# A change to a kernel

A Trainium2 kernel in raw Bass. Each change is traced through the code before it is run; then its result is given, and at the end why.

## The inputs

From the reference program:

~~~python
D_MODEL = 2048
BATCH = 1
SEQ = 512
DEPTH = 1
DEC_BATCH = 8
DEC_SEQ = 8
PAST_LEN = 4096
PAGE_SIZE = 128
N_META = 16
MIX_WIDTH = D_MODEL
GDN_HEAD_DIM = 128
GDN_HEADS = (MIX_WIDTH // 2) // GDN_HEAD_DIM
GDN_KEY_W = GDN_HEADS * GDN_HEAD_DIM
GDN_VAL_W = GDN_HEADS * GDN_HEAD_DIM
HG_HEAD_DIM = 128
HG_EXPAND = 128
HG_HEADS = (MIX_WIDTH - GDN_VAL_W) // HG_HEAD_DIM
HG_KEY_W = HG_HEADS * HG_EXPAND
HG_VAL_W = HG_HEADS * HG_HEAD_DIM
CONV_W = 4
CHUNK = 64
D_FF = 4 * D_MODEL
EPS = 1e-6
SPLIT_SIZES = (GDN_KEY_W, GDN_KEY_W, GDN_VAL_W, GDN_VAL_W, GDN_HEADS, GDN_HEADS,
               HG_KEY_W, HG_KEY_W, HG_VAL_W, HG_VAL_W)
N_IN = 2 * GDN_KEY_W + 2 * GDN_VAL_W + 2 * GDN_HEADS + 2 * HG_KEY_W + 2 * HG_VAL_W
kernel_name = "hymba_gdn_hgrn2_decoder_step"
_drawn_inputs = setup_inputs
def setup_inputs(seed: int = 0) -> dict:
    key = jax.random.key(seed)
    ks = jax.random.split(key, 20)
    f32 = jnp.float32
    nrm = lambda k, shape, s: jax.random.normal(k, shape, f32) * s
    dt = jnp.exp(jax.random.uniform(ks[9], (DEPTH, GDN_HEADS), f32)
                 * (math.log(0.1) - math.log(0.001)) + math.log(0.001))
    return {
        "x_prompt": nrm(ks[0], (BATCH, SEQ, D_MODEL), 1.0),
        "x_sample": nrm(ks[1], (DEC_BATCH, DEC_SEQ, D_MODEL), 1.0),
        "state_gdn_conv": nrm(ks[2], (DEPTH, DEC_BATCH, CONV_W - 1, 3 * GDN_KEY_W), 1.0),
        "state_gdn": nrm(ks[3], (DEPTH, DEC_BATCH, GDN_HEADS, GDN_HEAD_DIM, GDN_HEAD_DIM), 0.1),
        "state_hgrn": nrm(ks[4], (DEPTH, DEC_BATCH, HG_HEADS, HG_EXPAND, HG_HEAD_DIM), 0.5),
        "meta_tokens": nrm(ks[5], (N_META, D_MODEL), 1.0),
        "norm1_w": 1.0 + nrm(ks[6], (DEPTH, D_MODEL), 0.02),
        "w_in": nrm(ks[7], (DEPTH, D_MODEL, N_IN), D_MODEL ** -0.5),
        "conv_w": nrm(ks[8], (DEPTH, CONV_W, 3 * GDN_KEY_W), 0.5),
        "a_log": jnp.log(jax.random.uniform(ks[10], (DEPTH, GDN_HEADS), f32, 1.0, 16.0)),
        "dt_bias": dt + jnp.log(-jnp.expm1(-dt)),
        "gdn_norm_w": 1.0 + nrm(ks[11], (DEPTH, GDN_HEAD_DIM), 0.02),
        "hgrn_lb": nrm(ks[12], (DEPTH, HG_KEY_W), 0.1),
        "hgrn_norm_w": 1.0 + nrm(ks[13], (DEPTH, HG_HEAD_DIM), 0.02),
        "w_out": nrm(ks[14], (DEPTH, MIX_WIDTH, D_MODEL), MIX_WIDTH ** -0.5),
        "norm2_w": 1.0 + nrm(ks[15], (DEPTH, D_MODEL), 0.02),
        "w_up": nrm(ks[16], (DEPTH, D_MODEL, D_FF), D_MODEL ** -0.5),
        "w_down": nrm(ks[17], (DEPTH, D_FF, D_MODEL), D_FF ** -0.5),
        "final_norm_w": 1.0 + nrm(ks[18], (D_MODEL,), 0.02),
    }
def setup_inputs(seed=0):
    import zlib
    import numpy as np
    out = dict(_drawn_inputs(seed))
    spreads = {}
    factors = {'gdn_norm_w': 6.81, 'hgrn_norm_w': 6.804, 'norm2_w': 3.26, 'final_norm_w': 2.834}
    for name, (base, spread) in spreads.items():
        noise = np.random.default_rng([zlib.crc32(name.encode()), seed]).standard_normal(out[name].shape)
        drawn = base * np.exp(spread * noise) if base else spread * noise
        out[name] = __import__('jax').numpy.asarray(drawn.astype(out[name].dtype))
    for name, factor in factors.items():
        out[name] = (out[name] * factor).astype(out[name].dtype)
    return out
~~~

## The kernel

This version passes the check below. Parts that the changes do not touch are left out, as marked.

~~~python
from contextlib import ExitStack
import concourse.bass as bass
from concourse import mybir
F32 = mybir.dt.float32
F32R = mybir.dt.float32r
U8 = mybir.dt.uint8
ALU = mybir.AluOpType
ACT = mybir.ActivationFunctionType
AX = mybir.AxisListType
P = 128
D = 2048
KT = D // P
# ... lines 13 to 18 left out
HEADS = 8
# ... lines 20 to 29 left out
UK = 8
RAW = 4
# ... lines 32 to 36 left out
KP = KT // 2
FORMS = 7
UP_PAIRS = DFF // P // 2
CHUNKS = UP_PAIRS // KP
PAIRS = UP_PAIRS + CHUNKS * KP
BLOCKS = 6
IN_UNITS = 2 + 16 * HEADS
# ... lines 44 to 63 stand in the diff
def form_no(name):
    return F_ORDER.index(name) + 1
def ev_no(p, n):
    return 6 * p + n if p < UP_PAIRS else 6 * UP_PAIRS + FORMS * (p - UP_PAIRS) + n
def ev_end(p):
# ... lines 69 to 74 stand in the diff
FIRST_FORMS = len(F_ORDER) + FORMS
def window(p):
    return [(p - UP_PAIRS + i) % UP_PAIRS for i in range(KP)]
def block_loads(n):
    p = n // 4
# ... lines 80 to 94 left out
class Steps:
    def __init__(self, sem, names):
        self.sem, self.names, self.n = sem, list(names), len(names)
        self.next = 0
        assert len(set(self.names)) == self.n
    def done(self, ins, name):
        assert self.names[self.next % self.n] == name, (self.names[self.next % self.n], name)
        self.next += 1
# ... lines 103 to 105 left out
def spread(stages, first, last):
    n = len(stages)
    return {s: first + (i * (last - first)) // max(n - 1, 1) for i, s in enumerate(stages)}
INV = [b for b in LEVELS if b > 1]
T_STEPS = [f"{s}{b}" for b in INV[:-1] for s in ("p", "tp", "t")]
GDN_STAGES = {"gates": 0, "norms": 14, "rows": 15, "scores": 20, "turn_v": 21, "turn_k": 22, "ws0": 23, "turn_r0": 24,
              **spread(["t1"] + T_STEPS + ["p64", "tp64", "vn0", "st0"]
                       + [f"{s}_{c}" for c in range(1, NW) for s in ("ws", "vn", "st")], 25, 57),
              "out": 61}
HG_STAGES = {"gates": 0, "conv_in": 5, "gates_b": 8, "turn_v": 10, "turn_k": 18, "stw": 20, "diag": 22,
             **spread([f"l{b}" for b in LEVELS] + ["o", "out", "st0"], 24, 58)}
START_PE = ["conv_rows", "vec_rows"] + [f"turn{k}" for k in range(KT)] + ["rstd", "cols"]
START_ACT = ["ln", "exp", "a", "lb", "b_exp", "b_ln", "b_sig", "s_exp", "s_ln", "e_exp"]
START_DVE = ["params", "ssq0"] + [f"x{k}" for k in range(KT)] + ["ssum", "diag", "rstd", "lb0", "lb1", "lb2", "lb3",
             "one_lb", "dt", "clamp", "abs", "soft", "g", "b", "e_arg", "cols"]
GDN_PE = (["conv_in", "conv_out", "norms", "rows", "scores", "turn_v", "turn_k", "ws0", "turn_r0", "t1"] + T_STEPS
          + ["p64", "tp64", "vn0", "o0", "st0"] + [f"{s}_{c}" for c in range(1, NW) for s in ("ws", "vn", "st", "o")]
# ... lines 123 to 131 left out
HG_PE = ["turn_v", "turn_k", "stw", "diag"] + [f"l{b}" for b in LEVELS] + ["o0", "o", "out", "st0"]
HG_ACT = (["exp", "zexp", "ln", "lnlb", "sig", "zln", "zsig", "eb", "kdexp", "vt"] + [f"e{b}" for b in LEVELS]
          + ["o0", "o", "osq", "oln", "oexp"])
LEVEL_DVE = [s for i, b in enumerate(LEVELS[1:]) for s in ([f"a{LEVELS[i]}", f"q{b}", f"kk{b}"] + ([f"arg{2 * b}"] if b < 64 else []))]
HG_DVE = (["clamp", "zclamp", "g", "b", "k0", "k", "kdarg", "kd", "arg1", "vx", "kdt", "q1", "kk1", "arg2", "sc_0"]
          + [f"sc_{c}" for c in range(1, NW)] + ["diag", "qe", "zs"] + LEVEL_DVE + ["a64"]
          + ["y1", "y", "sb_scale", "sb"])
HG_POOL = ["zero"]
def hymba_kernel(nc, io):
    ctx = ExitStack()
    with ctx:
# ... lines 143 to 156 left out
        w_raw = sb("w_raw", [P, RAW, UK, P])
        w_hi = sb("w_hi", [P, 2, UK, P], F32R)
        w_lo = sb("w_lo", [P, 2, UK, P], F32R)
# ... lines 160 to 175 left out
        diag = x_tok[:, 0, 0:NW * P].rearrange("p (a b) -> p a b", a=NW)
# ... lines 177 to 240 left out
        def early_part(m):
            o, step = PART_AT[m]
# ... lines 243 to 253 left out
                x1 = sb("x1", [P, 4, KP, TH], stack=s2)
            w_hi3 = sb("w_hi3", [P, UK, P], F32R, stack=s)
            part = sb("part", [P, 4, TH], stack=s)
# ... lines 257 to 265 left out
        zsq = part[:, :, :].rearrange("p (a b) n -> p a (b n)", a=2)
# ... lines 267 to 286 left out
        def outs(q):
            return main[(OUT_T0 + q) % 2][:, :, 0:TH]
# ... lines 289 to 296 left out
        first_sum = mxf[:, 0:UK * P].rearrange("p (k n) -> p k n", k=UK)
# ... lines 298 to 302 left out
        s_w = [sem(f"weights_loaded{i}") for i in range(RAW)]
        s_hi = sem("weights_hi")
        s_lo = sem("weights_lo")
        s_unit = sem("unit_done")
        s_evac = sem("tile_evacuated")
# ... lines 308 to 325 left out
        s_x1st = [sem(f"x1_stored{i}") for i in range(2)]
# ... lines 327 to 329 left out
        s_tf = sem("token_form_made")
# ... lines 331 to 334 left out
        s_fhi = sem("form_hi")
        s_flo = sem("form_lo")
        s_fraw = [sem(f"form_loaded{i}") for i in range(FORMS)]
        s_step = [sem(f"step_forms_loaded{i}") for i in range(2)]
        s_tc = sem("product_copied")
# ... lines 340 to 345 left out
        s_zq = sem("z_squared")
# ... lines 347 to 352 left out
        s_fin_sum = sem("final_sums")
# ... lines 354 to 363 left out
        dset = Steps(sem("dve_settled"), ["diag"] + [f"l{b}" for b in LEVELS])
# ... lines 365 to 374 left out
        def _(sp):
# ... lines 376 to 381 left out
            def load(src, unit, ring):
                if not isinstance(unit, int) or unit >= RAW:
                    sp.wait_ge(s_lo, unit - RAW + 1)
                sp.dma_start(w_raw[:, ring], src).then_inc(s_w[ring], 16)
            for q in range(4):
                load_x(q)
                if q % 2:
# ... lines 389 to 400 stand in the diff
            def out_load(v):
                m, k0 = (v % EARLY, UK * (v // EARLY)) if v < 2 * EARLY else (v // 2, UK * (v % 2))
# ... lines 403 to 409 stand in the diff
                k0, k1 = MIX_GROUPS[i]
                sp.dma_start(raw[:, k0:k1, 0:NS], mix_dram[:, k0:k1, 0:NS]).then_inc(s_mixin[i], 16)
                sp.dma_start(raw[:, k0:k1, NS:TN], mix_dram[:, k0:k1, T0:N]).then_inc(s_mixin[i], 16)
            def early_residual(m):
# ... lines 414 to 429 left out
            for m in range(2, EARLY):
                early_residual(m)
            sp.wait_ge(s_unit, OUT_U0)
# ... lines 433 to 444 left out
            for i, (k0, k1) in enumerate(((4, 5), (5, KP))):
                for j in range(2):
                    rows = slice(2 * k0 + j, 2 * k1 + j - 1, 2)
                    sp.dma_start(x1_half(j, 0)[:, k0:k1, 0:NS], xT_dram[:, rows, 0:NS]).then_inc(s_xT[i], 16)
                    sp.dma_start(x1_half(j, 0)[:, k0:k1, NS:TH], xT_dram[:, rows, T0:NM + TH]).then_inc(s_xT[i], 16)
                    sp.dma_start(x1_half(j, 1)[:, k0:k1, :], xT_dram[:, rows, NM + TH:N]).then_inc(s_xT[i], 16)
            for v in range(11, 2 * KT):
                out_load(v)
            def load_block(n):
                p, j = n // 4, n % 4
                if n < 4:
                    sp.wait_ge(s_lo, MLP_U0 - 4 + n + 1)
                elif n < BLOCKS:
                    sp.wait_ge(s_flo, form_no("4"))
                else:
# ... lines 460 to 462 left out
                    else:
                        sp.wait_ge(s_lo, unit_of(q, 4 if f == 2 else 6) + 1)
# ... lines 465 to 476 left out
            def load_form(i):
                sp.wait_ge(s_unit, unit_of(UP_PAIRS - 1, i) + 1)
# ... lines 479 to 481 left out
            def load_z(p):
                d = p - UP_PAIRS
                if d < 2:
                    sp.wait_ge(s_ust[0], 16 * (UP_PAIRS // 2))
                    sp.wait_ge(s_x1st[0], 16 * KP)
                    sp.wait_ge(s_x1st[1], 16 * KP)
# ... lines 488 to 490 left out
            for n in range(4 * PAIRS):
                load_block(n)
                p = n // 4 - 1 if n % 4 == 0 else PAIRS - 1 if n == 4 * PAIRS - 1 else 0
                for i in {4 * UP_PAIRS + 2: (0, 1), 4 * UP_PAIRS + 4: (2,)}.get(n, ()):
# ... lines 495 to 497 left out
                for i in {4 * UP_PAIRS + 4: (3, 4), 4 * UP_PAIRS + 5: (5, 6)}.get(n, ()):
                    load_form(i)
            sp.wait_ge(s_unit, unit_of(PAIRS - 1, 1) + 1)
# ... lines 501 to 514 left out
        def _(pool):
            step = [0]
            def built(ins):
                step[0] += 1
                ins.then_inc(s_mask, 1)
                pool.wait_ge(s_mask, step[0])
# ... lines 521 to 666 left out
            for m in range(KT):
                pool.wait_ge(s_evac, OUT_T0 + EARLY + m + 1)
                if m >= 2:
                    pool.wait_ge(s_x1st[m % 2], 16 * (m // 2))
                pool.dma_start(x1_dram[m // 2][:, 2 * (m % 2):2 * (m % 2) + 2, :], x1_tile(m)).then_inc(s_x1st[m % 2], 16)
# ... lines 672 to 680 left out
            def store_z(p):
# ... lines 682 to 684 left out
                else:
                    e = d - KP * (CHUNKS - 1)
                    for r in range(2):
                        pool.wait_ge(s_zq, 2 * e + r + 1)
                        if e == 0 and r == 0:
                            pool.tensor_copy(zacc, zsq[:, 0, :]).then_inc(s_zacc, 1)
                        else:
                            pool.wait_ge(s_zacc, 2 * e + r)
                            pool.tensor_tensor(zacc, zacc, zsq[:, r, :], ALU.add).then_inc(s_zacc, 1)
# ... lines 694 to 725 left out
        def _(pe):
# ... lines 727 to 735 left out
            def unit(u_, ring, tile, tile_no, kx0, first, last_, after=None):
                pe.wait_ge(s_lo, u_ + 1)
                if first and not (isinstance(tile_no, int) and tile_no < 2):
                    pe.wait_ge(s_evac, tile_no - 1)
                for k in range(UK):
                    ins = ktile(mains(tile), ring, k, kx0 + k, first and k == 0, last_ and k == UK - 1)
                    if k == UK - 1:
                        ins.then_inc(s_unit, 1)
                    if after:
                        after(k)
# ... lines 746 to 762 left out
            def start_k(k):
                if k % UK == 0:
                    pe.wait_ge(s_lo, k // UK + 1)
# ... lines 766 to 768 left out
                if k % UK == UK - 1:
                    ins.then_inc(s_unit, 1)
# ... lines 771 to 775 left out
            cdve.wait(pe, "diag", 0)
# ... lines 777 to 800 left out
            def gdn(stage, h, first):
# ... lines 802 to 895 left out
                elif stage == "st0":
# ... lines 897 to 905 left out
                    gpe.done(ins, "st0")
# ... lines 907 to 926 left out
            def hg(stage, h, next_first):
                W = lambda steps, name: steps.wait(pe, name, h)
                if stage == "conv_in":
                    if next_first is not None:
                        conv_in(next_first, False)
                elif stage in ("gates", "gates_b"):
                    pass
                elif stage == "turn_v":
                    gact.wait(pe, "oln", h)
                    hpe.done(turns(0, lambda c: win(hv, c), range(NW)), "turn_v")
                elif stage == "turn_k":
                    W(hdve, "kd")
                    if next_first is not None:
                        gdve.wait(pe, "conv_in", next_first)
                    hpe.done(turns(2, lambda c: win(hkd, c), range(NW)), "turn_k")
# ... lines 942 to 949 left out
                elif stage == "diag":
                    for c in range(NW):
                        ins = mm(mxf[:, 1024 + P * c:1024 + P * c + P], win(hk, c), win(hq, c), start=True, stop=True)
                    hpe.done(ins, "diag")
# ... lines 954 to 974 left out
                elif stage == "st0":
                    for i in range(2):
                        ins = mm(bank(i, 0, 512), hkdt[:, 0, :], hvx[:, 4 * i:4 * i + 4, :], start=True, stop=True)
                    hpe.done(ins, "st0")
# ... lines 979 to 982 left out
            def conv_in(h, first):
                pe.wait_ge(s_hist, h * 16 + 16)
                if not first:
# ... lines 986 to 989 left out
            def mixer_at(stages, run_stage, j):
                def after(k):
                    for st, pos in stages.items():
                        if pos == UK * j + k:
                            run_stage(st)
                return after
            def head(h, first):
                for j in range(16):
                    if j < 8:
                        def run_stage(st):
                            if not first:
                                hg(st, h - 1, h)
                            elif st == "conv_in":
                                conv_in(0, True)
                            elif st == "l1":
                                small_cols()
# ... lines 1006 to 1012 stand in the diff
                head(h, False)
            def out_step(q, v, k, first, last_, unit_end):
                if q in (0, EARLY):
                    pe.wait_ge(s_k_lo, KT + K_ORDER.index(k) + 1)
                u_ = OUT_U0 + v
# ... lines 1018 to 1044 stand in the diff
                out = pbank(p, "abacaba"[i])
                t = p - UP_PAIRS
                for k in ks:
                    if t > 0 and k == KP - 1 and i in (0, 3):
                        pe.wait_ge(s_flo, step_forms(t, i // 3))
                    if p == 0 and i < 3:
                        pe.wait_ge(s_flo, form_no(f"{i}_{k}"))
                    kx = k if t < 0 else window(p)[k] % KP
                    for n, (w, x) in enumerate(((hi_slot(u_), f_hi), (hi_slot(u_), f_lo), (w_lo[:, u_ % 2], f_hi))):
                        ins = mm(out, w[:, k, :], x[:, kx, :], start=i in (0, 1, 3) and k == 0 and n == 0,
                                 stop=k == KP - 1 and n == 2, skip_group_check=True)
                    if k == KP - 1:
                        ins.then_inc(s_unit, 1)
            def product_waits(p, i):
                pe.wait_ge(s_lo, unit_of(p, i) + 1)
                if i == 0:
                    if p < 2:
                        pe.wait_ge(s_evac, OUT_T0 + EARLY + KT - 1 + p)
# ... lines 1063 to 1073 left out
                if p == UP_PAIRS:
                    pe.wait_ge(s_flo, len(F_ORDER) + i + 1)
                if p == 0 and i >= 3:
                    pe.wait_ge(s_flo, form_no({3: "3b", 4: "4", 5: "5b", 6: "6"}[i]))
            product_waits(0, 0)
# ... lines 1079 to 1090 stand in the diff
                        product_waits(p, i)
                        part_product(p, i, range(KP))
            def sums_of(ap, first, last_):
                for c in range(NW):
                    ins = mm(main[1][:, 0, c:c + 1], twin(ap, c), ones[:, 0:1], start=first and c == 0, stop=last_,
                             skip_group_check=True)
                return ins
# ... lines 1098 to 1103 left out
                    rows = xfin[:, m // 2, 2 * j:2 * j + 2, :] if m < KT - 2 else z[:, (PAIRS - 1) % 2, 2 * j:2 * j + 2, :]
                    ins = pe.transpose(dst, twin(rows.rearrange("p a n -> p (a n)"), c, n_), ident[:, :])
                return ins
            pe.wait_ge(s_ev, ev_no(PAIRS - 1, 4))
            pe.wait_ge(s_zacc, 2 * (KP - 1))
# ... lines 1109 to 1118 stand in the diff
                    pe.wait_ge(s_fin, 1)
                    pe.wait_ge(s_ev, ev_end(PAIRS - 1))
                if c >= 2:
                    pe.wait_ge(s_fin_act, c - 1)
# ... lines 1123 to 1125 left out
        def _(act):
            A = act.activation
            def hi(u_, ring):
                if isinstance(u_, int):
                    act.wait_ge(s_w[ring], 16 * (u_ // RAW + 1))
                    if u_ >= 2:
                        act.wait_ge(s_unit, u_ - 1)
                    A(w_hi[:, ring % 2], w_raw[:, ring], ACT.Copy).then_inc(s_hi, 1)
                else:
                    loop, per, base = u_
                    act.wait_ge(s_w[ring], loop * (16 * per // RAW) + 16 * (base // RAW + 1))
                    act.wait_ge(s_unit, loop * per + (base - 1))
                    A(w_hi[:, ring % 2], w_raw[:, ring], ACT.Copy).then_inc(s_hi, 1)
            def hi_at(loop, per, base):
                hi(loop * per + base if isinstance(loop, int) else (loop, per, base), base % RAW)
# ... lines 1141 to 1184 left out
            def gdn(stage, h, first):
                W = lambda steps, name: steps.wait(act, name, h)
                done = gact.done
                if stage == "gates":
                    W(gpe, "conv_out")
                    if not first:
# ... lines 1191 to 1193 left out
                    if not first:
# ... lines 1195 to 1200 left out
                    act.wait_ge(s_evac, h * 8 + 5)
# ... lines 1202 to 1243 left out
                elif stage == "st0":
# ... lines 1245 to 1266 left out
            def hg(stage, h):
                W = lambda steps, name: steps.wait(act, name, h)
                done = hact.done
                if stage == "gates":
                    act.wait_ge(s_evac, h * 8 + 7)
                    done(A(hf[:, :], hf[:, :], ACT.Exp, scale=-1.0), "exp")
                    act.wait_ge(s_evac, h * 8 + 9)
# ... lines 1274 to 1284 left out
                elif stage == "gates_b":
# ... lines 1286 to 1290 left out
                elif stage == "turn_v":
                    W(hpe, "turn_v")
                    done(A(hvt, wins(0), ACT.Copy), "vt")
                    decays(1, h)
                elif stage == "turn_k":
# ... lines 1296 to 1312 left out
            def split_hi(n):
                k = K_ORDER[n]
# ... lines 1315 to 1319 left out
                else:
                    g = [i for i, (k0, k1) in enumerate(MIX_GROUPS) if k0 <= k < k1][0]
                    act.wait_ge(s_mixin[g], 32)
                    A(h_hi[:, k, 0:TN], h_lo[:, k, 0:TN].bitcast(F32), ACT.Copy).then_inc(s_k_hi, 1)
            def head(h, first):
                for j in range(16):
                    hi_at(h, 16, 3 + j)
                    if j < 8:
                        for st, pos in HG_STAGES.items():
                            if pos // UK == j and not first:
                                hg(st, h - 1)
                        if first and j == 1:
                            small()
                    else:
# ... lines 1334 to 1340 stand in the diff
            for h in range(1, HEADS):
                head(h, False)
            hi(OUT_U0 + 1, (OUT_U0 + 1) % RAW)
            for st in HG_STAGES:
                hg(st, HEADS - 1)
                if st in EARLY_AT:
                    u_ = OUT_U0 + EARLY_AT[st] + 2
                    hi(u_, u_ % RAW)
                for n in SPLITS_HI.get(st, ()):
                    split_hi(n)
            def square(m):
                act.wait_ge(s_evac, OUT_T0 + EARLY + m + 1)
# ... lines 1353 to 1355 left out
            def scale(m):
                act.wait_ge(s_x1st[m % 2], 16 * (m // 2 + 1))
                A(x1_tile(m), x1_tile(m), ACT.Copy, scale=norm2_w[:, m:m + 1]).then_inc(s_xs, 1)
            def form_hi(name):
                i, k = int(name[0]), name[1:]
                f_hi = form(i)[0]
                src = {0: x1_half(0, 0), 1: x1_half(0, 0), 3: x1_half(1, 0), 4: x1_half(0, 1), 5: x1_half(1, 1),
                       6: x1_half(0, 0)}.get(i)
                if i < 3:
                    k = int(k[1:])
                    if i:
                        act.wait_ge(s_tf, 4 * k + (1 if i == 1 else 2))
                    else:
                        act.wait_ge(s_xs, 2 * k + 1)
                    A(f_hi[:, k, :], t2[:, :] if i == 2 else src[:, k, :], ACT.Copy).then_inc(s_fhi, 1)
                elif k == "a":
                    act.wait_ge(s_unit, MLP_U0)
                    act.wait_ge(s_xs, KT - 1)
                    A(f_hi[:, 0:KP - 1, :], src[:, 0:KP - 1, :], ACT.Copy).then_inc(s_fhi, 1)
                elif k == "b":
                    act.wait_ge(s_evac, OUT_T0 + EARLY + KT)
                    A(f_hi[:, KP - 1, :], src[:, KP - 1, :], ACT.Copy, scale=norm2_w[:, KT - 1:KT]).then_inc(s_fhi, 1)
                else:
                    act.wait_ge(s_tf, 4 * KP)
                    A(f_hi, src, ACT.Copy).then_inc(s_fhi, 1)
            for v in range(EARLY, 2 * KT):
                hi(OUT_U0 + v, (OUT_U0 + v) % RAW)
                for m in range(KT):
                    at_v = last_unit(EARLY + m) + 2
# ... lines 1385 to 1387 left out
                    if v == at_v + 1:
                        scale(m)
                        if m % 2 == 0:
                            form_hi(f"0_{k}")
                    if v == at_v + 2:
                        form_hi(f"{1 + m % 2}_{k}")
            def mlp_hi(p, i):
                u_ = unit_of(p, i)
                if i in (1, 2, 4, 5):
                    n_ = {1: 1, 2: 2, 4: 3, 5: 4}[i]
                    act.wait_ge(s_ws, 4 * p + n_)
                    src = wblock(4 * p + 2) if i == 4 else sum_slot(p, {1: 1, 2: 2, 5: 3}[i])
                else:
                    n_ = 4 * p + {0: 0, 3: 1, 6: 3}[i]
                    act.wait_ge(s_v[n_ % BLOCKS], block_count(n_))
                    src = wblock(n_)
                if u_ == MLP_U0 + 2:
                    act.wait_ge(s_flo, form_no("3a"))
                else:
                    act.wait_ge(s_unit, u_ - 1 if u_ < MLP_U0 + 2 else u_ - 2)
                A(hi_slot(u_), src, ACT.Copy).then_inc(s_hi, 1)
            def copy_product(p, n):
# ... lines 1410 to 1417 stand in the diff
            def u_square(p, n):
                act.wait_ge(s_ev, ev_no(p, 4 + 2 * n))
                if n == 0:
                    if p == 0:
                        act.wait_ge(s_flo, form_no("6"))
# ... lines 1423 to 1425 left out
            def z_finish(p, r):
# ... lines 1427 to 1431 left out
                A(two(zsq[:, r, :]), rows, ACT.Square).then_inc(s_zq, 1)
                act.wait_ge(s_zq, 2 * e + r + 1)
# ... lines 1434 to 1438 left out
            def step_load(t, group):
# ... lines 1440 to 1445 left out
                else:
# ... lines 1447 to 1449 left out
                    else:
                        act.wait_ge(s_flo, step_forms(t - 1, group))
                act.dma_start(dst, src).then_inc(s_step[group], 16)
            def step_hi(t, group):
# ... lines 1454 to 1457 left out
                act.wait_ge(s_unit, unit_of(UP_PAIRS + t - 1, 6 if group else 2) + 1)
                A(f[:, :, 0, q, :], f[:, :, 1, q, :].bitcast(F32) if t == 1 else stage[:, i0:i1, :], ACT.Copy).then_inc(s_fhi, 1)
            def slot(p, i):
                up = p < UP_PAIRS
                if up and 2 <= i <= 4:
                    copy_product(p, i - 2)
                if i < FORMS - 1:
                    mlp_hi(p, i + 1)
                elif p + 1 < PAIRS:
                    mlp_hi(p + 1, 0)
# ... lines 1468 to 1494 left out
            mlp_hi(0, 0)
            scale(KT - 2)
            form_hi("0_7")
            form_hi("1_7")
# ... lines 1499 to 1518 stand in the diff
            slot(0, 5)
            slot(0, 6)
            for p in range(1, PAIRS):
                for i in range(FORMS):
# ... lines 1523 to 1525 left out
            act.wait_ge(s_fin_sum, 1)
# ... lines 1527 to 1530 left out
            act.wait_ge(s_unit, unit_of(PAIRS, 0))
# ... lines 1532 to 1538 left out
        def _(dve):
            dve.memset(dve_spare[:, :], 0.0)
            TT, TS, STT = dve.tensor_tensor, dve.tensor_scalar, dve.scalar_tensor_tensor
            def lo(u_, ring, base=None):
                dve.wait_ge(s_hi, u_ + 1)
                TT(w_lo[:, ring % 2], w_raw[:, ring], w_hi[:, ring % 2].bitcast(F32), ALU.subtract).then_inc(s_lo, 1)
            def k_lo(src, k, n_, scale=None):
                dve.wait_ge(s_k_hi, n_ + 1)
                if scale is None:
# ... lines 1548 to 1568 left out
            dve.wait_ge(s_unit, 1)
            lo(2, 2)
            cact.wait(dve, "exp", 0)
            cdve.done(TT(diag[:, :, :], ident[:, :].unsqueeze(1).to_broadcast([P, NW, P]),
                         ssum[:, :].unsqueeze(2).to_broadcast([P, NW, P]), ALU.mult), "diag")
# ... lines 1574 to 1582 left out
            def small_start():
# ... lines 1584 to 1592 left out
                dve.wait_ge(s_unit, 2)
                cdve.wait(dve, "rstd", 0)
                TT(halves(bag), mains(0)[0:16], halves(rstd[0:16, :]), ALU.mult).then_inc(s_evac, 1)
                dve.wait_ge(s_rates, 32)
                dve.wait_ge(s_evac, 1)
# ... lines 1598 to 1614 left out
            def evacuate(tile, j, h):
                p = mains(tile)
                if j >= 3:
                    dst = {3: gz, 4: hq, 5: hf, 6: hv, 7: hz}[j]
                    TT(halves(dst[:, :]), p, halves(rstd[:, :]), ALU.mult).then_inc(s_evac, 1)
# ... lines 1620 to 1624 left out
                TT(u[:, j, UP0 + PRE + n1:UW], p[:, 1, :], rstd[:, HALF:N], ALU.mult).then_inc(s_evac, 1)
            def convolve(j, h):
                o = conv[:, j, :]
                for t in range(TAPS):
# ... lines 1629 to 1633 left out
                    if t == 0:
                        dve.wait_ge(s_evac, h * 8 + (2 + j))
# ... lines 1636 to 1644 left out
            def gdn(stage, h, first):
# ... lines 1646 to 1692 left out
                elif stage == "turn_k":
                    W(gpe, "turn_k")
# ... lines 1695 to 1716 left out
                elif stage == "st0":
# ... lines 1718 to 1720 left out
                    W(gpe, "st0")
                    W(gdve, "sb_scale")
                    done(TT(state[:, :, :], state[:, :, :], wins(0, SB), ALU.add), "sb")
                    if not first:
# ... lines 1725 to 1761 left out
            def take_level(i, h):
# ... lines 1763 to 1765 left out
                W(hdve, f"a{LEVELS[i - 1]}" if i else "diag")
# ... lines 1767 to 1776 left out
            def hg(stage, h, nxt):
                W = lambda steps, name: steps.wait(dve, name, h)
                done = hdve.done
                if stage == "conv_in":
                    if nxt is not None:
                        history(nxt)
                elif stage == "gates":
# ... lines 1784 to 1791 left out
                    done(scan(hb, hl), "b")
                    done(TS(hk, hf[:, :], pick(one_lb, h), None, ALU.mult), "k0")
                    W(hdve, "k0")
                    done(TT(hk, hk, heb, ALU.mult), "k")
# ... lines 1796 to 1803 stand in the diff
                    level_arg(0, h)
                elif stage == "turn_v":
                    W(hact, "vt")
                    if nxt is not None:
                        dve.wait_ge(s_gmix, h * 16 + 16)
                    else:
                        dve.wait_ge(s_k_lo, KT + K_ORDER.index(7) + 1)
                    done(TT(hvx, hvt[:, 0:1, :].to_broadcast([P, SB + 1, P]),
                            seq_rows[:, :].unsqueeze(2).to_broadcast([P, SB + 1, P]), ALU.mult), "vx")
                elif stage == "turn_k":
                    W(hpe, "turn_k")
# ... lines 1815 to 1824 left out
                elif stage == "diag":
                    W(hpe, "diag")
                    hpool.wait(dve, "zero", h)
                    settle(dve, dve_spare, dset, "diag", h)
                    done(dve.copy_predicated(ha, imask[:, :, :], wins(2)), "diag")
# ... lines 1830 to 1840 left out
                elif stage == "st0":
# ... lines 1842 to 1844 left out
                    W(hpe, "st0")
# ... lines 1846 to 1859 left out
            def save_last(h):
                dve.wait_ge(s_evac, h * 8 + 4)
# ... lines 1862 to 1868 left out
            def split_lo(n):
                k = K_ORDER[n]
                dve.wait_ge(s_k_hi, KT + n + 1)
                h = h_hi[:, k, 0:TN].bitcast(F32)
                if k in (7, 15):
                    src = go if k == 7 else ho
                    TT(h_lo[:, k, 0:NS], src[:, 0:NS], h[:, 0:NS], ALU.subtract)
                    TT(h_lo[:, k, NS:TN], src[:, T0:N], h[:, NS:TN], ALU.subtract).then_inc(s_k_lo, 1)
                else:
# ... lines 1878 to 1884 stand in the diff
                        dve.wait_ge(s_mask, MASK_STEPS)
                    if j != 5:
                        lo(h * 16 + (3 + j), (3 + j) % RAW)
                    if j < 8:
                        for st, pos in HG_STAGES.items():
                            if pos // UK == j:
                                if st == "l64":
                                    lo(h * 16 + (3 + j), (3 + j) % RAW)
                                if not first:
# ... lines 1894 to 1897 left out
                        if first:
# ... lines 1899 to 1905 left out
                            convolve(j - 4, h)
                        if j == 6:
                            save_last(h)
                    else:
# ... lines 1910 to 1916 stand in the diff
            for h in range(1, HEADS):
                head(h, False)
            dve.wait_ge(s_unit, OUT_U0)
            evacuate(0, 7, HEADS - 1)
            lo(OUT_U0 + 1, (OUT_U0 + 1) % RAW)
            def out_evac(q):
                dve.wait_ge(s_unit, out_done(q))
                if q < EARLY:
                    if q == 0:
                        dve.wait_ge(s_res[0], 96)
                    if q == 2:
                        dve.wait_ge(s_res[1], 48 * (EARLY - 2))
                    TT(early_part(q), outs(q), early_part(q), ALU.add).then_inc(s_evac, 1)
                    return
                m = q - EARLY
                if m == 0:
                    dve.wait_ge(s_evac, OUT_T0 + EARLY)
# ... lines 1934 to 1938 left out
                if m == EARLY:
                    dve.wait_ge(s_xT[0], 96)
                if m == EARLY + 2:
                    dve.wait_ge(s_xT[1], 96)
                TT(x1_tile(m), outs(q), early_part(m) if m < EARLY else x1_tile(m), ALU.add).then_inc(s_evac, 1)
            for st in HG_STAGES:
                hg(st, HEADS - 1, None)
                for n in SPLITS_LO.get(st, ()):
                    split_lo(n)
                if st in EARLY_AT:
                    q = EARLY_AT[st]
                    out_evac(q)
                    lo(OUT_U0 + q + 2, (OUT_U0 + q + 2) % RAW)
            def form_lo(name):
                i, k = int(name[0]), name[1:]
                f_hi, f_lo = form(i)
                f_hi = f_hi.bitcast(F32)
                src = {0: x1_half(0, 0), 1: x1_half(0, 0), 3: x1_half(1, 0), 4: x1_half(0, 1), 5: x1_half(1, 1),
                       6: x1_half(0, 0)}.get(i)
                dve.wait_ge(s_fhi, form_no(name))
                if i < 3:
                    k = int(k[1:])
                    ins = TT(f_lo[:, k, :], t2[:, :] if i == 2 else src[:, k, :], f_hi[:, k, :], ALU.subtract)
                elif k == "a":
                    ins = TT(f_lo[:, 0:KP - 1, :], src[:, 0:KP - 1, :], f_hi[:, 0:KP - 1, :], ALU.subtract)
                elif k == "b":
                    ins = STT(f_lo[:, KP - 1, :], src[:, KP - 1, :], norm2_w[:, KT - 1:KT], f_hi[:, KP - 1, :], ALU.mult,
                              ALU.subtract)
                else:
                    ins = TT(f_lo, src, f_hi, ALU.subtract)
                ins.then_inc(s_flo, 1)
            def token_form(k, n):
# ... lines 1971 to 1973 left out
                if n == 1:
                    dve.wait_ge(s_xs, 2 * k + 1)
                    dve.wait_ge(s_flo, form_no(f"0_{k}"))
                    ins = TT(x11, x12, x11, ALU.subtract)
                elif n == 2:
                    dve.wait_ge(s_evac, OUT_T0 + EARLY + KT) if last_ else dve.wait_ge(s_xs, 2 * k + 2)
                    dve.wait_ge(s_flo, form_no(f"1_{k}"))
# ... lines 1981 to 1983 left out
                else:
                    dve.wait_ge(s_tf, 4 * k + 2)
                    ins = STT(x11, x21, w, t2[:, :], ALU.mult, ALU.subtract) if last_ else TT(x11, x21, t2[:, :], ALU.subtract)
                ins.then_inc(s_tf, 1)
            for v in range(EARLY, 2 * KT):
                for q in range(EARLY + KT - 1):
                    if v == last_unit(q) + 2:
                        out_evac(q)
                lo(OUT_U0 + v, (OUT_U0 + v) % RAW)
                for m in range(KT):
                    at_v = last_unit(EARLY + m) + 2
                    k = m // 2
                    if v == at_v + 1:
                        if m % 2 == 0:
                            form_lo(f"0_{k}")
# ... lines 1999 to 2002 left out
                    if v == at_v + 2:
                        form_lo(f"{1 + m % 2}_{k}")
            def weight_sum(p, n):
                a11, a12, a21, a22 = (wblock(4 * p + j) for j in range(4))
                def loaded(j):
                    dve.wait_ge(s_v[(4 * p + j) % BLOCKS], block_count(4 * p + j))
                if n == 1:
                    loaded(2)
                    loaded(3)
                    if p == 1:
                        dve.wait_ge(s_sqs, KT)
                    if p:
                        dve.wait_ge(s_ws, 4 * p - 2)
                        dve.wait_ge(s_lo, unit_of(p - 1, 1) + 1)
                    ins = TT(sum_slot(p, 1), a21, a22, ALU.add)
                elif n == 2:
                    loaded(0)
                    dve.wait_ge(s_ws, 4 * p + 1)
                    if p:
                        dve.wait_ge(s_lo, unit_of(p - 1, 5) + 1)
                    ins = TT(sum_slot(p, 2), sum_slot(p, 1), a11, ALU.subtract)
                elif n == 3:
                    dve.wait_ge(s_ws, 4 * p + 1)
                    ins = TT(a21, a11, a21, ALU.subtract)
                else:
                    loaded(1)
                    dve.wait_ge(s_ws, 4 * p + 2)
                    dve.wait_ge(s_lo, unit_of(p, 2) + 1)
                    if p == 0:
                        dve.wait_ge(s_n2, 1)
                        dve.wait_ge(s_sqs, KT)
                    ins = TT(sum_slot(p, 3), a12, sum_slot(p, 2), ALU.subtract)
                ins.then_inc(s_ws, 1)
            def mlp_lo(p, i):
                u_ = unit_of(p, i)
                src = (wblock(4 * p + {0: 0, 3: 1, 4: 2, 6: 3}[i]) if i in (0, 3, 4, 6)
                       else sum_slot(p, {1: 1, 2: 2, 5: 3}[i]))
                dve.wait_ge(s_hi, u_ + 1)
                dve.wait_ge(s_unit, u_ - 1)
                TT(w_lo[:, u_ % 2], src, hi_slot(u_).bitcast(F32), ALU.subtract).then_inc(s_lo, 1)
            def take(p, i):
                a, b, c = (pbank(p, n) for n in "abc")
                if p >= UP_PAIRS:
                    o = z[:, p % 2]
                    dve.wait_ge(s_unit, unit_of(p, i) + 1)
# ... lines 2048 to 2056 left out
                dve.wait_ge(s_unit, unit_of(p, i) + 1)
# ... lines 2058 to 2085 left out
            def chunk_lo(i, half):
                f_hi, f_lo = form(i)
                ks = slice(half * (KP // 2), (half + 1) * (KP // 2))
                dve.wait_ge(s_fhi, len(F_ORDER) + i + 1)
                ins = TT(f_lo[:, ks, :], f_lo[:, ks, :].bitcast(F32), f_hi[:, ks, :].bitcast(F32), ALU.subtract)
                if half:
                    ins.then_inc(s_flo, 1)
            def step_lo(t, group):
# ... lines 2094 to 2097 left out
                TT(lo_, lo_.bitcast(F32) if t == 1 else stage[:, 4:8, :] if group else stage[:, 0:3, :],
                   f[:, :, 0, q, :].bitcast(F32), ALU.subtract).then_inc(s_flo, 1)
            def slot(p, i):
# ... lines 2101 to 2104 left out
                mlp_lo(p, i)
                if i == 1:
                    weight_sum(p, 3)
                if i == 3:
                    weight_sum(p, 4)
                if i >= 5 and p + 1 < PAIRS:
                    weight_sum(p + 1, i - 4)
# ... lines 2112 to 2128 left out
            weight_sum(0, 1)
            mlp_lo(0, 0)
            form_lo("0_7")
            token_form(KP - 1, 1)
            form_lo("1_7")
            out_evac(EARLY + KT - 1)
# ... lines 2135 to 2153 stand in the diff
            for p in range(1, PAIRS):
                for i in range(FORMS):
                    slot(p, i)
            take(PAIRS - 1, 5)
            take(PAIRS - 1, 6)
            dve.wait_ge(s_fin, 2)
            dve.wait_ge(s_unit, unit_of(PAIRS, 0))
# ... lines 2161 to 2188 left out
~~~

## The check

Each version is built for the chip and then run in the instruction-level simulator with its race detector on. The run must end, and the outputs must be finite and agree with the reference within bounds. A version can fail by a data race, a semaphore race, a deadlock, NaN or inf, wrong values, a read of memory that it has not written, or a refusal by the build. The simulator fills memory that was never written with NaN and refuses most reads of bytes that still belong to an earlier tile.

## Change 1, to the kernel above

~~~diff
--- before.py
+++ after.py
@@ -44,20 +44,24 @@
 OUT_U0 = IN_UNITS
 OUT_T0 = 1 + 8 * HEADS
 MLP_U0 = OUT_U0 + 2 * KT
-K_ORDER = [0, 1, 2, 3, 7, 4, 5, 6] + list(range(8, KT))
+K_ORDER = list(range(KT))
 MIX_GROUPS = [(0, 4), (4, 7), (8, 12), (12, 15)]
 UB = [0, 1, 2, 4, 5, 6, 7]
 BLOCK_AT = [2, 3, 0, 1, 4, 5]
 LATE_SPLITS = {"l2": (8,), "l4": (9,), "l8": (10,), "l16": (11,), "l32": (12,), "l64": (13,), "o": (14,), "out": (15,)}
-SPLITS_HI = {"gates": (3, 4), "gates_b": (5, 6), "turn_v": (7,), **LATE_SPLITS}
-SPLITS_LO = {"gates": (3,), "gates_b": (5,), "turn_v": (6,), "turn_k": (7,), **LATE_SPLITS}
+SPLITS_HI = {"gates": (7,), **LATE_SPLITS}
+SPLITS_LO = {"gates_b": (7,), **LATE_SPLITS}
 EARLY = 8
-EARLY_AT = {"l1": 0, "l2": 1, "l8": 2, "l32": 3, "o": 4, "out": 5}
-FILL_TO = {"gates": 3, "turn_v": 5, "turn_k": 6, "diag": 12, "l1": 16, "l2": 21, "l4": 26, "l8": 30, "l16": 34, "l32": 38, "l64": 43,
-           "o": 49, "out": 58, "st0": 71}
+EARLY_AT = {"diag": 0, "l1": 1, "l4": 2, "l16": 3, "l32": 4, "o": 5}
+FILL_TO = {"gates": 7, "turn_v": 12, "turn_k": 16, "diag": 19, "l1": 22, "l2": 27, "l4": 32, "l8": 36, "l16": 40, "l32": 45,
+           "l64": 50, "o": 56, "out": 64, "st0": 71}
+OUT_STEPS = ([(0, k) for k in range(KP - 1)] + [(1, k) for k in range(4)] + [(0, KP - 1)] + [(1, k) for k in range(4, KP)]
+             + [(q, k) for q in range(2, EARLY) for k in range(KP)]
+             + [(q, k) for q in range(EARLY, 2 * EARLY) for k in range(KP, KT)]
+             + [(q, k) for q in range(2 * EARLY, EARLY + KT) for k in range(KT)])
 PART_AT = [(0, 288), (11520, 288), (576, 288), (1152, 288), (10592, 288), (12200, 288), (12776, 288), (11168, 2184)]
 F_ORDER = ([f"{i}_{k}" for k in range(KP - 1) for i in range(3)]
-           + ["0_7", "1_7", "3a", "2_7", "3b", "4", "5a", "5b", "6"])
+           + ["0_7", "1_7", "3a", "3b", "2_7", "4", "5a", "5b", "6"])
 VEC_ROWS = 3 * KT + HEADS + 2
 def unit_of(p, i):
     return MLP_U0 + FORMS * p + i
@@ -69,6 +73,8 @@
     return ev_no(p, 6 if p < UP_PAIRS else FORMS)
 def last_unit(q):
     return q if q < 2 * EARLY else 2 * (q - EARLY) + 1
+def unit_order(h, i):
+    return {13: 14, 14: 13}.get(i, i) if h == HEADS - 1 else i
 def out_done(q):
     return OUT_U0 + last_unit(q) + 1
 STEPS = PAIRS - UP_PAIRS
@@ -389,12 +395,13 @@
                     j = q // 2
                     load(w_in[:, UK * j:UK * j + UK, 4 * GK:4 * GK + P], j, j)
             def head(h):
-                for j in range(16):
+                for i in range(16):
+                    j = unit_order(h, i)
                     col = (0 if j < 8 else HG0) + (j % 8) // 2 * GK
                     k0 = UK * (j % 2)
                     src = (w_in[:, k0:k0 + UK, col + h * P:col + h * P + P] if isinstance(h, int)
                            else w_in[:, k0:k0 + UK, bass.ds(h * P + col, P)])
-                    load(src, h * 16 + (2 + j), (2 + j) % RAW)
+                    load(src, h * 16 + (2 + i), (2 + i) % RAW)
             head(0)
             for h in range(1, HEADS):
                 head(h)
@@ -403,7 +410,7 @@
                 load(w_out[:, k0:k0 + UK, m * P:m * P + P], OUT_U0 + v, (OUT_U0 + v) % RAW)
             for v in range(4):
                 out_load(v)
-            sp.wait_ge(s_unit, OUT_U0 - 1)
+            sp.wait_ge(s_unit, OUT_U0 - 2)
             sp.wait_ge(s_gmix, 16 * (HEADS - 1))
             raw = h_lo[:, :, :].bitcast(F32)
             def mix_load(i):
@@ -1006,7 +1013,8 @@
                         after = mixer_at(HG_STAGES, run_stage, j)
                     else:
                         after = mixer_at(GDN_STAGES, lambda st: gdn(st, h, first), j - 8)
-                    unit(h * 16 + (2 + j), j % 2, 1 + j // 2, h * 8 + (1 + j // 2), UK * (j % 2), j % 2 == 0, j % 2 == 1,
+                    t = unit_order(h, j)
+                    unit(h * 16 + (2 + j), j % 2, 1 + t // 2, h * 8 + (1 + t // 2), UK * (t % 2), t % 2 == 0, t % 2 == 1,
                          after=after)
             head(0, True)
             for h in range(1, HEADS):
@@ -1018,27 +1026,23 @@
                 ins = ktile(outs(q), u_ % 2, k % UK, k, first, last_, TH)
                 if unit_end:
                     ins.then_inc(s_unit, 1)
-            def out_tile(q):
-                m, vs = (q, [q]) if q < 2 * EARLY else (q - EARLY, [2 * (q - EARLY), 2 * (q - EARLY) + 1])
-                k0 = UK if EARLY <= q < 2 * EARLY else 0
-                ks = K_ORDER[0:UK] if q == 0 else list(range(k0, k0 + UK * len(vs)))
-                for i, k in enumerate(ks):
-                    v = vs[i // UK]
-                    if i % UK == 0:
-                        pe.wait_ge(s_lo, OUT_U0 + v + 1)
-                    if i == 0:
-                        pe.wait_ge(s_evac, OUT_T0 + q - 1)
-                    out_step(q, v, k, i == 0, i == len(ks) - 1, i % UK == UK - 1)
-                    yield
-            early = (step for q in range(EARLY + KT) for step in out_tile(q))
+            def out_tile(q, k):
+                v = q if q < 2 * EARLY else 2 * (q - EARLY) + k // UK
+                if k % UK == 0:
+                    pe.wait_ge(s_lo, OUT_U0 + v + 1)
+                k0, k1 = (0, KP) if q < EARLY else (KP, KT) if q < 2 * EARLY else (0, KT)
+                if k == k0:
+                    pe.wait_ge(s_evac, OUT_T0 + q - 1)
+                out_step(q, v, k, k == k0, k == k1 - 1, k % UK == UK - 1)
+            early = iter(OUT_STEPS)
             filled = 0
             for st in HG_STAGES:
                 hg(st, HEADS - 1, None)
                 while filled < FILL_TO.get(st, 0):
-                    next(early)
+                    out_tile(*next(early))
                     filled += 1
-            for step in early:
-                pass
+            for q, k in early:
+                out_tile(q, k)
             def part_product(p, i, ks):
                 f_hi, f_lo = form(i)
                 u_ = unit_of(p, i)
@@ -1079,12 +1083,12 @@
             part_product(0, 0, range(KP - 1))
             product_waits(0, 1)
             part_product(0, 1, range(KP - 1))
+            part_product(0, 0, [KP - 1])
+            part_product(0, 1, [KP - 1])
             pe.wait_ge(s_sqs, KT)
             for half in range(2):
                 ins = mm(mx[:, 2 + half, 0:TH], ones[:, :], sq_sum[:, half * TH:half * TH + TH], start=True, stop=True)
             ins.then_inc(s_n2, 1)
-            part_product(0, 0, [KP - 1])
-            part_product(0, 1, [KP - 1])
             for p in range(PAIRS):
                 for i in range(FORMS):
                     if p or i > 1:
@@ -1109,10 +1113,10 @@
             sums_of(zacc, True, False)
             pe.wait_ge(s_zq, 2 * KP - 1)
             sums_of(zsq[:, 0, :], False, False)
+            pe.wait_ge(s_zq, 2 * KP)
+            sums_of(zsq[:, 1, :], False, True).then_inc(s_fin_sum, 1)
             pe.wait_ge(s_xfin, 16)
             turn_tiles(0, 0, KT - 2)
-            pe.wait_ge(s_zq, 2 * KP)
-            sums_of(zsq[:, 1, :], False, True).then_inc(s_fin_sum, 1)
             pe.wait_ge(s_zf, 2 * KP)
             for c in range(NW):
                 if c == 1:
@@ -1334,7 +1338,7 @@
                         for st, pos in GDN_STAGES.items():
                             if pos // UK == j - 8:
                                 if st == "out" and h == HEADS - 1:
-                                    for n in range(3):
+                                    for n in range(KP - 1):
                                         split_hi(n)
                                 gdn(st, h, first)
             head(0, True)
@@ -1410,8 +1414,11 @@
                 i, dst = ((0, 0), (1, 3), (2, 1))[n]
                 act.wait_ge(s_unit, unit_of(p, i) + 1)
                 if p == 0 and n == 0:
+                    act.wait_ge(s_flo, form_no("3a"))
+                    act.wait_ge(s_x1st[1], 16 * KP)
+                if p == 0 and n == 1:
                     act.wait_ge(s_flo, form_no("3b"))
-                    act.wait_ge(s_x1st[1], 16 * KP)
+                    act.wait_ge(s_tf, 4 * KP)
                 if p:
                     act.wait_ge(s_sqr, 2 * p - 1 + (n == 1))
                 A(part[:, dst, :], pbank(p, "aba"[n]), ACT.Copy).then_inc(s_tc, 1)
@@ -1499,20 +1506,20 @@
             mlp_hi(0, 1)
             form_hi("3a")
             square(KT - 1)
+            form_hi("3b")
             mlp_hi(0, 2)
+            copy_product(0, 0)
             form_hi("2_7")
-            form_hi("3b")
-            form_hi("4")
-            copy_product(0, 0)
             mlp_hi(0, 3)
             copy_product(0, 1)
+            form_hi("4")
             act.wait_ge(s_n2, 1)
             A(two(rstd), mx[:, 2:4, 0:TH], ACT.Ln, bias=eps[:, :], scale=1.0 / D).then_inc(s_n2l, 1)
+            mlp_hi(0, 4)
             act.wait_ge(s_n2l, 1)
             A(rstd[:, 0:TN], rstd[:, 0:TN], ACT.Exp, scale=-0.5).then_inc(s_n2l, 1)
             form_hi("5a")
             form_hi("5b")
-            mlp_hi(0, 4)
             copy_product(0, 2)
             form_hi("6")
             mlp_hi(0, 5)
@@ -1796,8 +1803,6 @@
                 elif stage == "gates_b":
                     W(hdve, "b")
                     done(end_arg(hkd, hb), "kdarg")
-                    if nxt is None:
-                        split_lo(4)
                     W(hact, "kdexp")
                     W(hdve, "k")
                     done(TT(hkd, hkd, hk, ALU.mult), "kd")
@@ -1878,7 +1883,10 @@
                     TT(h_lo[:, k, 0:TN], h_lo[:, k, 0:TN].bitcast(F32), h, ALU.subtract).then_inc(s_k_lo, 1)
             def head(h, first):
                 for j in range(16):
-                    if j % 2 == 0 and not (first and j == 0):
+                    done = j % 2 == 0
+                    if h == HEADS - 1 and j >= 14:
+                        done = j == 15
+                    if done and not (first and j == 0):
                         dve.wait_ge(s_unit, h * 16 + (2 + j))
                         evacuate(j // 2, (j // 2 - 1) % 8, h)
                     if first and j == 0:
@@ -1910,7 +1918,7 @@
                         for st, pos in GDN_STAGES.items():
                             if pos // UK == j - 8:
                                 if st == "out" and h == HEADS - 1:
-                                    for n in range(3):
+                                    for n in range(KP - 1):
                                         split_lo(n)
                                 gdn(st, h, first)
             head(0, True)
@@ -2135,19 +2143,19 @@
             mlp_lo(0, 1)
             weight_sum(0, 2)
             form_lo("3a")
+            form_lo("3b")
             token_form(KP - 1, 2)
+            mlp_lo(0, 2)
+            form_lo("2_7")
             token_form(KP - 1, 3)
-            mlp_lo(0, 2)
             token_form(KP - 1, 4)
-            form_lo("2_7")
-            form_lo("3b")
+            mlp_lo(0, 3)
+            weight_sum(0, 3)
             form_lo("4")
-            weight_sum(0, 3)
-            mlp_lo(0, 3)
+            mlp_lo(0, 4)
             weight_sum(0, 4)
             form_lo("5a")
             form_lo("5b")
-            mlp_lo(0, 4)
             form_lo("6")
             slot(0, 5)
             slot(0, 6)
~~~

### Trace

1. Hunks in order.
- Constants: `K_ORDER` becomes identity, `SPLITS_*`, `EARLY_AT` and `FILL_TO` are retimed, and `OUT_STEPS` is new. `F_ORDER` puts "3b" before "2_7".
- `unit_order` swaps units 13 and 14 of head 7: sp loads, PE tiles, and the DVE evacuation moved from j=14 to 15.
- sp waits `OUT_U0 - 2`, formerly -1.
- `out_tile` runs single steps.
- The last k of products 0 and 1 precedes the squares' matmul.
- The final sums precede `turn_tiles`.
- Seven splits run at head 7's "out", formerly three; the inline `split_lo(4)` goes.
- `copy_product` waits change, and the act and DVE sequences at the MLP start are reordered.

2. Swapped units, head 7 (first index 114). PE order: j=12 gives t=12, tile 63, k 0-7; j=13 gives t=14, tile 64, k 0-7; j=14 gives t=13, tile 63, k 8-15; j=15 gives t=15, tile 64, k 8-15. sp loads with the same `unit_order` into ring `(2 + i) % RAW`, so weights match. Tile 64 opens at j=13 with `pe.wait_ge(s_evac, 63)`, which is tile 62's evacuation; DVE does that at j=12 after `s_unit` 126 (j=11). Both tiles are open at once but lie in different `main` halves by parity, so neither start flag clears the other's bits. Closed.

3. Evacuation of tile 63: at j=15 DVE waits `s_unit` 129, meaning index 128 (j=14) is complete, then `evacuate(7, 6, h)`. PE's j=15 writes the other main. Could this new wait lock? PE's j=15 needs `s_lo` 130, from `lo(129)` at DVE j=14, ahead of the wait. The following `lo(130)` already needed `s_hi` 131, whose act instruction waits `s_unit` 129. No new edge. Evacuation counts stay in order (hv 64, hz 65).

4. Early overwrite of `h_lo` rows 0-6. sp waits `s_unit` 128: indices up to 127 (j=13) are complete. Those are the last readers of k 0-7. The last two units read k 8-15. The loads for rows 8-14 belong after `sp.wait_ge(s_unit, OUT_U0)`; their call lines are left out. Act's `split_hi(0..6)` runs at j=15 after `hi(130)` has waited `s_unit` 129, and waits `s_mixin[g]` 32. sp reaches those loads after `out_load(3)`, needing `s_lo` 130, already issued at DVE j=14. No cycle.

5. k=7. Act splits it after "gates", as before (old n=4 was k=7). DVE now does `split_lo(7)` after "gates_b". Is `go` overwritten first? `hvx` is guarded in "turn_v" by `s_k_lo` KT+8; split 7 brings exactly KT+8, one stage earlier. In ordinary heads DVE waits for `s_gmix` only at that same write, so the printed guards place the reuse there, not in "gates_b". Removing inline `split_lo(4)` keeps counts aligned: seven, then the eighth.

6. PE steps. Steps 1-7 are (0,0..6), 8-11 are (1,0..3), 12 is (0,7), 13-16 are (1,4..7).
- (0,0) needs `s_evac` 64 and `s_lo` 131; (1,0) needs 65 and 132. DVE supplies these before its stage loop.
- Each q=1 k is preceded by q=0's `s_k_lo` wait for it or a higher one. Step 12 needs KT+8, from DVE after "gates_b", with PE's turn_v already issued.
- Unit increments remain 130 then 131. The two outputs use separate mains.

7. Fill against evacuation.
- diag: `out_evac(0)` waits `s_unit` 131, met at step 12 inside the turn_v fill. The diag fill reaches (2,0), needing `s_evac` 66 and `s_lo` 133; DVE supplies both after diag, whose PE part comes before the fill.
- l1: `out_evac(1)` needs step 16, filled at turn_k. l2's (3,0), step 25, needs `s_lo` 134 from l1.
- l4 needs step 24 (l2), l16 step 32 (l4), l32 step 40 (l16), o step 48 (l64). Each is already filled.
- Fill consumers: l8 starts q=4 with `s_lo` 135 from l4; l32 starts q=5 with 136 from l16; l64 starts q=6 with 137 from l32; out starts q=7 with 138 from o.
- st0: (8,8..14) needs `s_evac` 72 and `s_lo` 139, from DVE's v=8 iteration after its loop. The k splits through 15 are earlier.
`s_res` loads feed `out_evac(0)` one stage sooner; their waits are left out, but sp issues them ahead of `s_unit` OUT_U0 or near it.

8. Form order. Act makes 0_7, 1_7, 3a, 3b, 2_7, 4, 5a, 5b, 6; DVE the same; both match `F_ORDER`. `form_no("4")` stays 27, so `load_block` is unchanged and still follows the token forms. 3b reads x21 row 7 scaled, after the last evacuation; `token_form` 4 only reads x21 with the scale. `t2` is written by n=2, read by 2_7, and still read by n=4.

9. `copy_product(0,0)` now waits only 3a. Does `part[:, 0]` overlay bytes that 3b or a token form still reads? `w_hi3` is 4096 bytes and its first write waits 3a; `part` follows it at 4096. Rows are 288*4 = 1152 bytes. If the base is x21's, as those guards suggest, part 0 covers 4096-5248 (rows 3-4), part 1 ends at 6400, and part 3 covers 7552-8704 (rows 6-7). Rows 0-6 are finished by 3a and earlier token forms; row 7 needs 3b and n=4. The second copy, to dst 3, waits `form_no("3b")` and `s_tf` 32. The guards fit this layout, though the allocation base is left out. The stored copy is covered by `s_x1st[1]`.

10. Deadlock walk at the MLP start.
- DVE `mlp_lo(0,2)` needs act's `mlp_hi(0,2)` (3a and `s_ws` 2, both earlier) and product 0, which PE now completes without `s_sqs`.
- `form_lo("2_7")` needs act past copy 0 and `s_tf` 30: satisfied.
- Copy 1 needs product 1 and `s_tf` 32, which follows 2_7 on DVE. Act has issued 2_7 by then.
- `mlp_lo(0,3)` needs `mlp_hi(0,3)`, ahead of copy 1. `form_lo("4")` needs copy 1 past.
- `mlp_hi(0,4)` needs `s_ws` 3, given before `form_lo("4")`, and `s_n2`, which needs only squares and products 0 and 1.
- `mlp_lo(0,4)` needs product 2, fed by 2_7 and copy 0. `weight_sum(0,4)` needs `s_n2`. No loop.
Slots: hi reuse waits u-2 and lo reuse waits u-1, unchanged.

11. PE squares' matmul moved after products 0 and 1. Both orders are on one queue, and the old order put this matmul, with its start flag, before the last k of these still open products, so their banks are separate.

12. Final sums. `s_fin_sum` now fires before `turn_tiles(0, ...)`, so act may read `main[1]` while transposes run. Could they share its bank? The old order put those transposes inside the open sum group; the Trainium skill's PSUM page says a start or transpose clears the bank's bits, which would have destroyed the partial sums. Hence the bank is different. `s_zq` 2*KP comes from act with no printed dependence on these transposes.

13. No fault is reached. The riskiest access is the early `part[:, 0]` write over old x1 bytes, closed by the 3a wait, with the 3b and `s_tf` waits for `part[:, 3]`. Next is the lowered sp wait, closed by the swap that puts the last k 0-7 reader at index 127. Left-out residual waits and the base address keep some doubt. The forecast is a pass.

Verdict before the run: it passes the check (chance of passing: 80 in 100).

### Result

The version passed the check. It also gave the right result on a Trainium2 chip.

## Why change 1 passed

A near version failed with a data race:

~~~text
RaceCondition: Single-core race (core 0)
READ(x1) without proper synchronization with prior op WRITE(part) which is Activation instruction #784, but this READ is only synchronized with Activation instructions through #783.
Prior Instruction I-26375 : ACT Activation wait:S[unit_done]>=164 out=[dt.float32@part_set+864:[[1152, 128], [1, 288]]] in=[dt.float32@main1_set+512:[[1024, 128], [1, 288]], 0, 1, 0] func=ActivationFunctionType.Copy  update:S[product_copied]++1
[cut]
~~~

From that version to this one:

~~~diff
--- before.py
+++ after.py
@@ -1415,6 +1415,9 @@
                 act.wait_ge(s_unit, unit_of(p, i) + 1)
                 if p == 0 and n == 0:
+                    act.wait_ge(s_flo, form_no("3a"))
+                    act.wait_ge(s_x1st[1], 16 * KP)
+                if p == 0 and n == 1:
                     act.wait_ge(s_flo, form_no("3b"))
-                    act.wait_ge(s_x1st[1], 16 * KP)
+                    act.wait_ge(s_tf, 4 * KP)
                 if p:
                     act.wait_ge(s_sqr, 2 * p - 1 + (n == 1))
@@ -1508,6 +1511,6 @@
             copy_product(0, 0)
             form_hi("2_7")
+            mlp_hi(0, 3)
             copy_product(0, 1)
-            mlp_hi(0, 3)
             form_hi("4")
             act.wait_ge(s_n2, 1)
~~~

The easiest place to break was `copy_product(0, 1)`, which writes `part[:, 3]` over old `x1` bytes. Before the change, `form_hi("4")` stood ahead of both copies on the activation queue, and its `act.wait_ge(s_tf, 4 * KP)` covered them. The change moves that form behind copy 1. `form_hi("2_7")`, still ahead, waits only for `s_tf` 30.

The near version shows the gap. Its write is `part_set+864`, and 864 = 3 × 288, so the destination is `part[:, 3]`. The wait `unit_done>=164` is `unit_of(0, 1) + 1` with `MLP_U0` = 162. That is copy 1. In the near version it has no first-pass wait of its own; the waits of copy 0, ahead of it on the queue, covered "3b" and the stores, but not the last token forms. The message does not name the reading instruction; it is likely `STT(x11, x21, w, t2[:, :], ...)` of `token_form(KP - 1, 4)`.

This version gives copy 1 `act.wait_ge(s_tf, 4 * KP)`, that is 32, and keeps "3b". Copy 0 writes `part[:, 0]` and waits for "3a" and the stores. The deciding rule comes from message and code: a compute write that reuses another buffer's bytes must be ordered, by a wait or an explicit drain, after every engine's last read of them. Whether the near version gives wrong numbers on a chip was not run.

The trace in hindsight. The forecast was right. Step 9 decided it. It put `part[:, 3]` at bytes 7552-8704, across `x21` rows 6-7 (row 7 would be 8064-9216), and required both 3b and `s_tf` 32. The near version's message agrees that `part` slot 3 shares bytes with `x1`. 

Step 9 rested on a left-out allocation base, step 4 on left-out mix-load calls, step 5 on left-out uses of `go`, and step 7 on left-out waits ahead of the `s_res` loads. Steps 11 and 12 inferred separate banks from the old order. Step 12 also cites the PSUM page too broadly: the page says that a transpose clears the bits whatever its flag only for 1- or 2-byte elements, so for fp32 tiles the inference needs a start flag on the transposes, which the printed call does not show. The simulator pass settles these doubts for the checker. The chip run shows only a right result. Step 13 ranked the `part[:, 0]` write first, while the near version failed at `part[:, 3]`.

To carry over. When an instruction that carries a wait is moved behind others on its queue, list which later writes relied on that wait. Give each write into reused bytes its own wait for the last reader of its slice.
